# A change to a kernel

A Trainium2 kernel in Tile for eight cores. Each change is traced through the code before it is run; then its result is given, and at the end why.

## The inputs

From the reference program:

~~~python
D_MODEL = 2048
BATCH = 1
SEQ = 512
DEPTH = 1
CHUNK = 64
N_META = 16
PAD_LEAD = CHUNK - N_META
EPS = 1e-6
SSD_HEADS = 32
SSD_HEAD_DIM = 64
D_SSD = SSD_HEADS * SSD_HEAD_DIM
SSD_GROUPS = 8
SSD_HEADS_PER_GROUP = SSD_HEADS // SSD_GROUPS
D_STATE = 128
CONV_WIDTH = 4
D_CONV = D_SSD + 2 * SSD_GROUPS * D_STATE
ATT_Q_HEADS = 16
ATT_KV_HEADS = 4
ATT_REP = ATT_Q_HEADS // ATT_KV_HEADS
ATT_HEAD_DIM = 64
D_ATT = ATT_Q_HEADS * ATT_HEAD_DIM
D_KV = ATT_KV_HEADS * ATT_HEAD_DIM
WINDOW = 128
WINDOW_CHUNKS = WINDOW // CHUNK
BAND = (WINDOW_CHUNKS + 1) * CHUNK
ROPE_THETA = 10000.0
D_MIX = D_SSD + D_ATT
D_IN_PROJ = D_SSD + D_CONV + SSD_HEADS + D_ATT + 2 * D_KV + D_ATT
kernel_name = "hymba_ssd_swa_sink_streaming_layer"
_drawn_inputs = setup_float32
def setup_float32(seed: int = 0) -> dict:
    key = jax.random.key(0)
    ks = jax.random.split(key, 14)
    f32 = jnp.float32
    x = jax.random.normal(ks[0], (BATCH, SEQ, D_MODEL), f32)
    meta_tokens = jax.random.normal(ks[1], (N_META, D_MODEL), f32)
    norm_pre_w = 1.0 + 0.01 * jax.random.normal(ks[2], (DEPTH, D_MODEL), f32)
    w_in = jax.random.normal(ks[3], (DEPTH, D_MODEL, D_IN_PROJ), f32) * D_MODEL ** -0.5
    conv_w = jax.random.normal(ks[4], (DEPTH, CONV_WIDTH, D_CONV), f32) * CONV_WIDTH ** -0.5
    conv_b = 0.02 * jax.random.normal(ks[5], (DEPTH, D_CONV), f32)
    dt0 = jnp.exp(jax.random.uniform(ks[6], (DEPTH, SSD_HEADS), f32,
                                     minval=math.log(1e-3), maxval=math.log(1e-1)))
    dt_bias = dt0 + jnp.log(-jnp.expm1(-dt0))
    a_log = jnp.log(jax.random.uniform(ks[7], (DEPTH, SSD_HEADS), f32, minval=1.0, maxval=16.0))
    d_skip = 1.0 + 0.01 * jax.random.normal(ks[8], (DEPTH, SSD_HEADS), f32)
    ssd_norm_w = 1.0 + 0.01 * jax.random.normal(ks[9], (DEPTH, D_SSD), f32)
    attn_sinks = 0.5 * jax.random.normal(ks[10], (DEPTH, ATT_Q_HEADS), f32)
    w_out = jax.random.normal(ks[11], (DEPTH, D_MIX, D_MODEL), f32) * D_MIX ** -0.5
    norm_post_w = 1.0 + 0.01 * jax.random.normal(ks[12], (DEPTH, D_MODEL), f32)
    return {"x": x, "meta_tokens": meta_tokens, "norm_pre_w": norm_pre_w, "w_in": w_in,
            "conv_w": conv_w, "conv_b": conv_b, "dt_bias": dt_bias, "a_log": a_log,
            "d_skip": d_skip, "ssd_norm_w": ssd_norm_w, "attn_sinks": attn_sinks,
            "w_out": w_out, "norm_post_w": norm_post_w}
def setup_float32(seed=0):
    import zlib
    import numpy as np
    out = dict(_drawn_inputs(seed))
    spreads = {}
    factors = {'norm_pre_w': 5.152,
     'd_skip': 64.0,
     'ssd_norm_w': 63.424,
     'attn_sinks': 8.0,
     'norm_post_w': 46.9,
     'conv_b': 8.0}
    for name, (base, spread) in spreads.items():
        noise = np.random.default_rng([zlib.crc32(name.encode()), seed]).standard_normal(out[name].shape)
        drawn = base * np.exp(spread * noise) if base else spread * noise
        out[name] = __import__('jax').numpy.asarray(drawn.astype(out[name].dtype))
    for name, factor in factors.items():
        out[name] = (out[name] * factor).astype(out[name].dtype)
    return out
def setup_inputs():
    return {k: jnp.asarray(v).astype(jnp.bfloat16) for k, v in setup_float32(0).items()}
~~~

## The kernel

This version passes the check below. Lines that stand in the diff are not repeated here, as marked.

~~~python
import ml_dtypes
import numpy as np
import concourse.bass as bass
from concourse import mybir
F32 = mybir.dt.float32
BF = mybir.dt.bfloat16
ACTF = mybir.ActivationFunctionType
ALU = mybir.AluOpType
AX = mybir.AxisListType
EPS = 1e-6
NK = 16
NT = 4
META = 16
SEQ = 512
TOK = SEQ + META
C_Z, C_XS, C_B, C_C, C_DT, C_Q, C_K, C_V, C_G = 0, 2048, 4096, 5120, 6144, 6176, 7200, 7456, 7712
def input_shard_spec():
    eight = ("core_a", "core_b", "hbm")
    return {
        "dt_bias": (None, eight),
        "a_log": (None, eight),
        "d_skip": (None, eight),
        "attn_sinks": (None, eight),
        "ssd_norm_w": (None, eight),
    }
def _constants():
    p = np.arange(128)
    ident = np.eye(128)
    triu = (p[:, None] <= p[None, :]).astype(np.float64)
    strict = (p[:, None] > p[None, :]).astype(np.float64)
    key = np.arange(256)[None, :]
    late = (p >= 64)[:, None]
    bad0 = ((key >= 16) & (key < 128)) | (~late & (key >= 192))
    bad = (~late & (key >= 192)) | (late & (key < 64))
    mask0, mask = np.where(bad0, -30000.0, 0.0), np.where(bad, -30000.0, 0.0)
# ... lines 36 to 45 stand in the diff
    for t in range(NT):
        pos[:, t] = META + 128 * t + p
# ... lines 48 to 113 stand in the diff
    for lo, n, col in ((C_B - 2048, 128, 0), (C_C - 2048, 128, 128), (0, 256, 256)):
        G.dma_start(out=rows[0:4, col:col + n], in_=cvw[:, bass.ds(lo + pidg * n, n)])
        G.dma_start(out=rows[4:5, col:col + n], in_=cvb[:, bass.ds(lo + pidg * n, n)])
    G.dma_start(out=rows[5:6, 256:512], in_=ins["ssd_norm_w"][:, :])
    small = sb.tile([128, 16], BF, name="small")
    G.dma_start(out=small[:, 0:4], in_=ins["dt_bias"][:, :].partition_broadcast(128))
# ... lines 120 to 143 stand in the diff
    G.memset(onesb[:], 1.0)
    kt = sb.tile([128, 128 + SEQ], BF, name="kt")
    G.memset(kt[:, 0:128], 0.0)
    qt = [sb.tile([128, SEQ], BF, name=f"qt{h}") for h in range(2)]
    G.memset(qt[0][64:128, :], 0.0)
    G.memset(qt[1][0:64, :], 0.0)
# ... lines 150 to 156 stand in the diff
    def bank(tag, shape, dt=F32):
        return ps.tile(shape, dt, name=tag, tag=tag, bufs={"tp": 2, "acc": 3, "s": 3}[tag])
    nw = sb.tile([128, 16], F32, name="nw")
    pw = sb.tile([128, 4, 6], F32, name="pw")
    hnT = sb.tile([128, NK, TOK], BF, name="hnT")
# ... lines 162 to 168 stand in the diff
        T.transpose(p[:], nw_rows[:], ident[0:16, 0:16])
        V.tensor_copy(nw[:], p[:])
    def setup_params():
        p = bank("tp", [128, 4, 6], BF)
# ... lines 173 to 178 stand in the diff
        col = 128 * t
        for half in range(2):
            p = bank("tp", [128, 8, 128], BF)
            for j in range(8):
                k = 8 * half + j
                T.transpose(p[:, j, 0:n], src[:, 128 * k:128 * k + 128], ident[0:n, 0:n])
# ... lines 185 to 191 stand in the diff
    rec = [sb.tile([128, 2048], BF, name=f"rec{t}") for t in range(NT)]
    junk, junk2 = rec[2], rec[3]
    scrap = sb.tile([128, 512], BF, name="scrap")
    def sumsq(t):
        n = 128 if t < NT else META
        src = xt[t] if t < NT else xm
        if t % 2 == 0:
            act(junk[0:n, :], src[:], ACTF.Square, accum_out=ss[0:n, t:t + 1])
# ... lines 200 to 236 stand in the diff
    dAhf = sb.tile([128, 5, 4], F32, name="dAhf")
    dAlf = sb.tile([128, 5, 4], F32, name="dAlf")
    ecd = sb.tile([128, 2, 5, 4], F32, name="ecd")
    negsink = sb.tile([128, 2], F32, name="negsink")
    sink = sb.tile([128, 2], F32, name="sink")
    dsk = sb.tile([128, 2, 128], BF, name="dsk")
    rbc = sb.tile([128, TOK], F32, name="rbc")
    def dt_batch():
        tmp = [sb.tile([128, 5, 4], F32, name=f"dtt{i}") for i in range(4)]
        aneg = sb.tile([128, 4], F32, name="aneg")
        act(aneg[:], small[:, 4:8], ACTF.Exp)
        bc = lambda ap: ap.unsqueeze(1).broadcast_to([128, 5, 4])
        V.tensor_tensor(tmp[0][:], dtr[:], bc(small[:, 0:4]), ALU.add)
        V.scalar_tensor_tensor(tmp[1][:], tmp[0][:], -1.0, tmp[0][:], ALU.mult, ALU.max)
        act(tmp[2][:], tmp[1][:], ACTF.Exp, scale=-1.0)
        act(tmp[3][:], tmp[2][:], ACTF.Ln, bias=1.0)
        V.scalar_tensor_tensor(dt[:], tmp[0][:], 0.0, tmp[3][:], ALU.max, ALU.add)
        dA = sb.tile([128, 5, 4], F32, name="dA")
        V.scalar_tensor_tensor(dA[:], dt[:], -1.0, bc(aneg[:]), ALU.mult, ALU.mult)
        V.tensor_copy(dAh[:], dA[:])
        V.tensor_tensor(dAl[:], dA[:], dAh[:], ALU.subtract)
        V.tensor_copy(dAhf[:], dAh[:])
        V.tensor_copy(dAlf[:], dAl[:])
        V.tensor_copy(sink[:], small[:, 12:14])
        V.tensor_scalar(negsink[:], small[:, 12:14], -1.0, None, ALU.mult)
        for a in range(2):
            V.tensor_tensor(
                dsk[:, a, :].rearrange("p (r c) -> p r c", r=2),
                ident[:].rearrange("p (r c) -> p r c", r=2),
                small[:, 8 + 2 * a:10 + 2 * a].unsqueeze(2).broadcast_to([128, 2, 64]),
                ALU.mult,
            )
    def cums():
        p = bank("s", [128, 2, 5, 4])
        fl = lambda a: a.rearrange("p t r -> p (t r)")
        for i, m in enumerate((triu, onesb[:])):
            T.matmul(p[:, i].rearrange("p t r -> p (t r)"), m, fl(dAh[:]), start=True, stop=False)
            T.matmul(p[:, i].rearrange("p t r -> p (t r)"), m, fl(dAl[:]), start=False, stop=True)
        act(ecd[:], p[:], ACTF.Exp)
    def rstd_bc():
        p = bank("s", [128, SEQ])
        pm = bank("s", [128, META])
        for t in range(5):
            n = 128 if t < NT else META
            d = wk.tile([128, 128], F32, name="diag")
            V.tensor_scalar(d[0:n, 0:n], ident[0:n, 0:n], rstd[0:n, t:t + 1], None, ALU.mult)
            dst = p[:, 128 * t:128 * t + 128] if t < NT else pm[:]
            T.matmul(dst, ones[0:n, :], d[0:n, 0:n], start=True, stop=True)
        V.tensor_copy(rbc[:, 0:SEQ], p[:])
        V.tensor_copy(rbc[:, SEQ:TOK], pm[:])
    xb = [sb.tile([128, TOK], BF, name=f"xb{c}") for c in range(4)]
    def project_x(c):
        p = bank("acc", [128, SEQ])
        pm = bank("s", [128, META])
        for k in range(NK):
            w = wx[:, k, 128 * c:128 * c + 128]
            T.matmul(p[:], w, hnT[:, k, 0:SEQ], start=k == 0, stop=k == NK - 1)
            T.matmul(pm[:], w, hnT[:, k, SEQ:TOK], start=k == 0, stop=k == NK - 1)
            if k % 4 == 3 and k != NK - 1:
                yield
        V.tensor_tensor(u[c][:, 3:19], pm[:], rbc[:, SEQ:TOK], ALU.mult)
        V.tensor_tensor(u[c][:, 19:3 + TOK], p[:], rbc[:, 0:SEQ], ALU.mult)
        v = wk.tile([128, TOK], F32, name="cv")
        act(v[:], u[c][:, 0:TOK], ACTF.Identity, scale=pw[:, c, 0:1], bias=pw[:, c, 4:5])
# ... lines 301 to 312 stand in the diff
        p = bank("tp", [128, 2, 128], BF)
        if t < NT:
            T.transpose(p[:, 0, :], qkb[t][:, 0:128], ident[:])
        T.transpose(p[:, 1, 0:n], qkb[t][0:n, 128:256], ident[0:n, 0:n])
        if t < NT:
            c = slice(128 * t, 128 * t + 128)
            S.copy(qt[0][0:64, c], p[0:64, 0, :])
            S.copy(qt[1][64:128, c], p[64:128, 0, :])
            V.tensor_copy(kt[:, 128 + 128 * t:256 + 128 * t], p[:, 1, :])
        else:
            V.tensor_copy(kt[:, 0:n], p[:, 1, 0:n])
    def att2(t):
        p = bank("s", [128, 2, 256])
        m = mask0 if t == 0 else mask
        for h in range(2):
            T.matmul(p[:, h, :], qt[h][:, 128 * t:128 * t + 128], kt[:, 128 * t:128 * t + 256], start=True, stop=False)
            T.matmul(p[:, h, :], ident[:], m, start=False, stop=True)
        mx = wk.tile([128, 2], F32, name="mx")
        V.tensor_reduce(mx[:], p[:], AX.X, ALU.max)
        nm = wk.tile([128, 2], F32, name="nm")
        V.scalar_tensor_tensor(nm[:], mx[:], -0.125, negsink[:], ALU.mult, ALU.min)
        pe = wk.tile([128, 2, 256], BF, name="pe")
        rs = wk.tile([128, 2], F32, name="rs")
        for h in range(2):
            act(pe[:, h, :], p[:, h, :], ACTF.Exp, scale=0.125, bias=nm[:, h:h + 1], accum_out=rs[:, h:h + 1])
        es = wk.tile([128, 2], F32, name="es")
        V.tensor_tensor(es[:], sink[:], nm[:], ALU.add)
        act(es[:], es[:], ACTF.Exp)
        V.tensor_tensor(rs[:], rs[:], es[:], ALU.add)
        rd = wk.tile([128, 2], F32, name="rd", bufs=4)
        V.reciprocal(rd[:], rs[:])
        st["att", t] = pe, rd
    def att3(t):
        pe, rd = st["att", t]
        p = bank("tp", [128, 4, 128], BF)
        for h in range(2):
            for i in range(2):
                T.transpose(p[:, 2 * h + i, :], pe[:, h, 128 * i:128 * i + 128], ident[:])
        pt = wk.tile([128, 4, 128], BF, name="pt")
        S.copy(pt[:], p[:])
        st["pt", t] = pt
    def att4(t):
        _, rd = st["att", t]
        pt = st["pt", t]
        p = bank("s", [128, 2, 64])
        for h in range(2):
# ... lines 359 to 377 stand in the diff
    def seg(t):
# ... lines 379 to 385 stand in the diff
        act(E[t][:], p[:], ACTF.Exp)
    bx = lambda ap, n=128: ap.unsqueeze(2).broadcast_to([n, 4, 64])
    def ssd_meta():
        n = META
        rh = wk.tile([128, 2, 4], BF, name="mrh")
        p = bank("s", [128, 4])
        T.matmul(p[0:n, :], strict[0:n, 0:n], dAh[0:n, 4, :], start=True, stop=False)
        T.matmul(p[0:n, :], strict[0:n, 0:n], dAl[0:n, 4, :], start=False, stop=True)
        de = wk.tile([128, 4], F32, name="mde")
        act(de[0:n, :], p[0:n, :], ACTF.Exp)
        V.tensor_tensor(de[0:n, :], de[0:n, :], dt[0:n, 4, :], ALU.mult)
        q = bank("tp", [128, 3, 128], BF)
        for i, c in enumerate((2, 3, 0)):
            T.transpose(q[0:n, i, :], xb[c][:, 0:n], ident[:])
        xd = wk.tile([128, 256], BF, name="mxd")
        V.tensor_tensor(xd[0:n, :].rearrange("p (r c) -> p r c", r=4), q[0:n, 0:2, :].rearrange("p a (r c) -> p (a r) c", r=2), bx(de[0:n, :], n), ALU.mult)
        bt = wk.tile([128, 128], BF, name="mbt")
        V.tensor_copy(bt[0:n, :], q[0:n, 2, :])
        p2 = bank("s", [128, 256])
        T.matmul(p2[:], bt[0:n, :], xd[0:n, :], start=True, stop=True)
        V.tensor_copy(hst[0][:].rearrange("p r c -> p (r c)"), p2[:])
        S.copy(hsb[0][:], p2[:])
    def ssd1(t):
        lo = META + 128 * t
        q = bank("tp", [128, 3, 128], BF)
        for i, c in enumerate((2, 3, 0)):
            T.transpose(q[:, i, :], xb[c][:, lo:lo + 128], ident[:])
        xd = wk.tile([128, 256], BF, name="xd")
        V.tensor_tensor(xd[:].rearrange("p (r c) -> p r c", r=4), q[:, 0:2, :].rearrange("p a (r c) -> p (a r) c", r=2), bx(dt[:, t, :]), ALU.mult)
        bt = wk.tile([128, 128], BF, name="bt")
        S.copy(bt[:], q[:, 2, :])
        xe = wk.tile([128, 256], BF, name="xe")
        V.tensor_tensor(xe[:].rearrange("p (r c) -> p r c", r=4), xd[:].rearrange("p (r c) -> p r c", r=4), E[t][:, :, 127:128].broadcast_to([128, 4, 64]), ALU.mult)
        p = bank("s", [128, 128])
        T.matmul(p[:], xb[0][:, lo:lo + 128], xb[1][:, lo:lo + 128], start=True, stop=True)
        cb = wk.tile([128, 128], BF, name="cb")
        V.tensor_tensor(cb[:], p[:], triu, ALU.mult)
        M = wk.tile([128, 4, 128], BF, name="M")
        V.tensor_tensor(M[:], E[t][:], cb[:].unsqueeze(1).broadcast_to([128, 4, 128]), ALU.mult)
        st["ssd", t] = xd, bt, xe, M
    def ssd2(t):
        lo = META + 128 * t
        xd, bt, xe, M = st["ssd", t]
        p = bank("s", [128, 2, 256])
        for a in range(2):
            T.matmul(p[:, 0, 128 * a:128 * a + 128], xb[2 + a][:, lo:lo + 128], dsk[:, a, :], start=True, stop=False, skip_group_check=True)
            for r in (2 * a, 2 * a + 1):
                T.matmul(p[:, 0, 64 * r:64 * r + 64], M[:, r, :], xd[:, 64 * r:64 * r + 64], start=False, stop=True, skip_group_check=True)
        T.matmul(p[:, 1, :], xb[1][:, lo:lo + 128], hsb[t][:], start=True, stop=True, skip_group_check=True)
        if t < NT - 1:
            p2 = bank("s", [128, 256])
            T.matmul(p2[:], bt[:], xe[:], start=True, stop=True)
            G.tensor_tensor(hst[t + 1][:], hst[t][:], bx(ecd[:, 1, t, :]), ALU.mult)
            V.tensor_tensor(hst[t + 1][:], hst[t + 1][:], p2[:].rearrange("p (r c) -> p r c", r=4), ALU.add)
            V.tensor_copy(hsb[t + 1][:], hst[t + 1][:].rearrange("p r c -> p (r c)"))
        y = wk.tile([128, 256], F32, name="y")
# ... lines 442 to 459 stand in the diff
        for i in range(2):
            V.tensor_scalar(mixT[t][:, i, :], q[:, i, :], pw[:, 2 + i, 5:6], None, ALU.mult)
        S.copy(mixT[t][:, 2, :], q[:, 2, :])
    fin = [sb.tile([128, 256], BF, name=f"fin{t}") for t in range(NT)]
    gat = xt
    same = sb.tile([128, 128], F32, name="same")
    def out_proj(t, cc):
        part = wk.tile([128, 2048], BF, name="part")
        for c in range(4):
            p = bank("acc", [128, 512])
            for k in range(3):
                T.matmul(p[:], mixT[t][:, k, :], wo[:, k, 512 * c:512 * c + 512], start=k == 0, stop=k == 2)
            dst = part[:, 512 * c:512 * c + 512]
            if c % 2 == 0:
                S.copy(dst, p[:])
            else:
                V.tensor_copy(dst, p[:])
        inc = cc.remote_dma_broadcast_einops(rec[t][:], part[:], remote_sem=cc.sems[t], rearrange="R (S j) c -> S (R j) c")
        cc.wait_inc(cc.sems[t], 16, acquire=[rec[t][:]])
    def finish(t, cc):
        p = bank("s", [128, 256])
        for g in range(8):
            T.matmul(p[:], sel[:, g, :], rec[t][:, 256 * g:256 * g + 256], start=g == 0, stop=g == 7)
        s2 = wk.tile([128, 2], F32, name="s2")
# ... lines 484 to 553 stand in the diff
            finish(3, cc)
~~~

## The check

Each version is built for the chip and then run in the instruction-level simulator with its race detector on. The run must end, and the outputs must be finite and agree with the reference within bounds. A version can fail by a data race, a semaphore race, a deadlock, NaN or inf, wrong values, a read of memory that it has not written, or a refusal by the build. The simulator fills memory that was never written with NaN and refuses most reads of bytes that still belong to an earlier tile. Tile gives a tile its slot at its first write; tiles of one tag take their slots in the order in which the code first writes them, while other ready work may be reordered; a deadlock over slots is found when the kernel is built. The race detector takes semaphore waits and drains, with what follows from them, as order. Queue order serves between TensorE's matmuls and transposes, except in the row-tile case below; on another engine it does not order a compute instruction's write after an earlier compute instruction's read, whatever the distance. It also counts as data races, when nothing orders them, two engines on one PSUM bank and 32-partition quadrant, reads included; two matmuls from different row tiles of one tiling mode into one bank and quadrant; and two Pool instructions in which different Q7 cores both read or both write the same 16 partitions, the cores being counted from each operand's start partition. A wait on an engine's compute instruction covers its earlier compute instructions. Most reads of SBUF or PSUM bytes last written under another tensor's name are refused, padding included.

## Change 1, to the kernel above

~~~diff
--- before.py
+++ after.py
@@ -36,10 +36,12 @@
     sel = np.zeros((128, 8, 128))
     for g in range(8):
         for q in range(128):
-            sel[q, g, g * 16 + q % 16] = 1.0
-    same = (p[:, None] % 16 == p[None, :] % 16).astype(np.float64)
-    early = np.concatenate([ident], 1)
-    late_c = np.concatenate([triu, strict, mask0, mask, sel.reshape(128, -1), same], 1)
+            sel[q, g, (q % 16) * 8 + g] = 1.0
+    same = (p[:, None] // 8 == p[None, :] // 8).astype(np.float64)
+    pick = np.zeros((128, 128))
+    pick[:8] = p[None, :] % 8 == np.arange(8)[:, None]
+    one = np.concatenate([triu, strict, mask0, mask], 1)
+    two = np.concatenate([sel.reshape(128, -1), same, pick], 1)
     half = 32
     inv = 10000.0 ** (-np.arange(half) / half)
     pos = np.zeros((128, 5))
@@ -48,66 +50,79 @@
     pos[:, 4] = p
     ang = pos[:, :, None] * inv[None, None, :]
     cos, sin = np.cos(ang), np.sin(ang)
-    rope = np.concatenate([cos, cos, -sin, sin], 2)
-    return (
-        early.astype(ml_dtypes.bfloat16),
-        late_c.astype(ml_dtypes.bfloat16),
-        rope.reshape(128, -1).astype(np.float32),
-    )
+    rope = np.concatenate([cos, -sin, sin], 2)
+    b = ml_dtypes.bfloat16
+    return ident.astype(b), one.astype(b), two.astype(b), rope.reshape(128, -1).astype(np.float32)
 def kernel(tc, ins, outs):
     nc = tc.nc
     out = outs[0]
-    early_np, late_np, rope_np = _constants()
-    d_early = nc.inline_tensor(early_np, name="k_early")
-    d_late = nc.inline_tensor(late_np, name="k_late")
-    d_rope = nc.inline_tensor(rope_np, name="k_rope")
+    consts = [nc.inline_tensor(a, name=f"k_const{i}") for i, a in enumerate(_constants())]
     with (
         tc.sbuf_pool(name="sb", bufs=1) as sb,
         tc.sbuf_pool(name="wk", bufs=2) as wk,
         tc.psum_pool(name="ps", bufs=1) as ps,
     ):
-        _body(tc, nc, ins, out, d_early, d_late, d_rope, sb, wk, ps)
-def _body(tc, nc, ins, out, d_early, d_late, d_rope, sb, wk, ps):
+        _body(tc, nc, ins, out, consts, sb, wk, ps)
+def _body(tc, nc, ins, out, consts, sb, wk, ps):
+    d_ident, d_one, d_two, d_rope = consts
     V, S, G, T = nc.vector, nc.scalar, nc.gpsimd, nc.tensor
     act = S.activation
-    S.preload_act_table_set("natural_log_exp_and_others")
+    S.preload_act_table_set("exp_and_others")
     x = ins["x"][0]
     w_in = ins["w_in"][0].rearrange("(k p) c -> p k c", p=128)
     w_out = ins["w_out"][0]
+    load = nc.sync.dma_start
     ident = sb.tile([128, 128], BF, name="ident")
-    S.dma_start(out=ident[:], in_=d_early[:, :])
+    S.dma_start(out=ident[:], in_=d_ident[:, :])
     nw_rows = sb.tile([16, 128], BF, name="nw_rows")
     S.dma_start(out=nw_rows[:], in_=ins["norm_pre_w"][0].rearrange("(k p) -> k p", p=128))
-    xt = []
-    for t in range(NT):
-        one = sb.tile([128, 2048], BF, name=f"x{t}")
-        S.dma_start(out=one[:], in_=x[128 * t:128 * t + 128, :])
-        xt.append(one)
+    xt = [sb.tile([128, 2048], BF, name=f"x{t}") for t in range(NT)]
     xm = sb.tile([META, 2048], BF, name="xm")
-    S.dma_start(out=xm[:], in_=ins["meta_tokens"][:, :])
+    def load_x(t):
+        load(out=xt[t][:], in_=x[128 * t:128 * t + 128, :])
+    wz = sb.tile([128, NK, 256], BF, name="wz")
+    wx = sb.tile([128, NK, 512], BF, name="wx")
+    wdt = sb.tile([128, NK, 4], BF, name="wdt")
+    wq = sb.tile([128, NK, 384], BF, name="wq")
+    wo = sb.tile([128, 3, 2048], BF, name="wo")
+    xres = sb.tile([128, NT, 256], BF, name="xres")
+    one = sb.tile([128, 768], BF, name="one")
+    two = sb.tile([128, 1280], BF, name="two")
+    rope = sb.tile([128, 5, 96], F32, name="rope")
+    load_x(0)
     pid = nc.sync.partition_id()
     pidg = nc.gpsimd.partition_id()
-    wq = sb.tile([128, NK, 260], BF, name="wq")
-    for h in range(2):
-        ks = slice(8 * h, 8 * h + 8)
-        nc.sync.dma_start(out=wq[:, ks, 0:128], in_=w_in[:, ks, bass.ds(C_Q + pid * 128, 128)])
-        nc.sync.dma_start(out=wq[:, ks, 128:192], in_=w_in[:, ks, bass.ds(C_K + (pid // 2) * 64, 64)])
-        nc.sync.dma_start(out=wq[:, ks, 192:256], in_=w_in[:, ks, bass.ds(C_V + (pid // 2) * 64, 64)])
-        nc.sync.dma_start(out=wq[:, ks, 256:260], in_=w_in[:, ks, bass.ds(C_DT + pid * 4, 4)])
-    wx = sb.tile([128, NK, 512], BF, name="wx")
-    nc.sync.dma_start(out=wx[:, :, 0:128], in_=w_in[:, :, bass.ds(C_B + pid * 128, 128)])
-    nc.sync.dma_start(out=wx[:, :, 128:256], in_=w_in[:, :, bass.ds(C_C + pid * 128, 128)])
-    nc.sync.dma_start(out=wx[:, :, 256:512], in_=w_in[:, :, bass.ds(C_XS + pid * 256, 256)])
-    wz = sb.tile([128, NK, 384], BF, name="wz")
-    nc.sync.dma_start(out=wz[:, :, 0:256], in_=w_in[:, :, bass.ds(C_Z + pid * 256, 256)])
-    nc.sync.dma_start(out=wz[:, :, 256:384], in_=w_in[:, :, bass.ds(C_G + pid * 128, 128)])
-    wo = sb.tile([128, 3, 2048], BF, name="wo")
-    nc.sync.dma_start(out=wo[:, 0:2, :], in_=w_out[bass.ds(pid * 256, 256), :].rearrange("(k p) c -> p k c", p=128))
-    nc.sync.dma_start(out=wo[:, 2, :], in_=w_out[bass.ds(2048 + pid * 128, 128), :])
-    xres = sb.tile([128, NT, 256], BF, name="xres")
-    for t in range(NT):
-        for g in range(8):
-            pass
+    def load_w(dst, col, n, unit, who=None):
+        who = pid if who is None else who
+        load(out=dst, in_=w_in[:, unit, bass.ds(col + who * n, n)])
+    ha, hb, al = slice(0, 8), slice(8, 16), slice(0, 16)
+    load_w(wz[:, ha, :], C_Z, 256, ha)
+    load_x(1)
+    load_w(wz[:, hb, :], C_Z, 256, hb)
+    load_x(2)
+    load_x(3)
+    load(out=xm[:], in_=ins["meta_tokens"][:, :])
+    load_w(wx[:, ha, 256:512], C_XS, 256, ha)
+    load_w(wx[:, hb, 256:512], C_XS, 256, hb)
+    load_w(wdt[:], C_DT, 4, al)
+    load(out=one[:], in_=d_one[:, :])
+    load_w(wx[:, :, 0:128], C_B, 128, al)
+    load_w(wx[:, :, 128:256], C_C, 128, al)
+    load_w(wq[:, :, 256:320], C_K, 64, al, pid // 2)
+    load_w(wq[:, :, 320:384], C_V, 64, al, pid // 2)
+    load_w(wq[:, :, 0:128], C_Q, 128, al)
+    load(out=rope[:], in_=d_rope[:, :].rearrange("p (t c) -> p t c", t=5))
+    load_w(wq[:, :, 128:256], C_G, 128, al)
+    load(out=wo[:, 0:2, :], in_=w_out[bass.ds(pid * 256, 256), :].rearrange("(k p) c -> p k c", p=128))
+    load(out=wo[:, 2, :], in_=w_out[bass.ds(2048 + pid * 128, 128), :])
+    load(out=two[:], in_=d_two[:, :])
+    load(
+        out=xres[:],
+        in_=x.rearrange("(t r j) (g c) -> r (j g) t c", t=NT, r=8, g=8)[bass.ds(pid, 1)].rearrange("r p t c -> (r p) t c"),
+    )
+    triu, strict = one[:, 0:128], one[:, 128:256]
+    mask0, mask = one[:, 256:512], one[:, 512:768]
+    sel = two[:, 0:1024].rearrange("p (g c) -> p g c", g=8)
     rows = sb.tile([6, 512], BF, name="rows")
     G.memset(rows[:], 0.0)
     cvw, cvb = ins["conv_w"][0], ins["conv_b"]
@@ -120,24 +135,15 @@
     G.dma_start(out=small[:, 4:8], in_=ins["a_log"][:, :].partition_broadcast(128))
     G.dma_start(out=small[:, 8:12], in_=ins["d_skip"][:, :].partition_broadcast(128))
     G.dma_start(out=small[:, 12:14], in_=ins["attn_sinks"][:, :].partition_broadcast(128))
-    late = sb.tile([128, 128 * 15], BF, name="late")
-    G.dma_start(out=late[:], in_=d_late[:, :])
-    triu, strict = late[:, 0:128], late[:, 128:256]
-    mask0, mask = late[:, 256:512], late[:, 512:768]
-    sel = late[:, 768:1792].rearrange("p (g c) -> p g c", g=8)
-    same_bf = late[:, 1792:1920]
-    rope = sb.tile([128, 5, 128], F32, name="rope")
-    G.dma_start(out=rope[:], in_=d_rope[:, :].rearrange("p (t c) -> p t c", t=5))
-    wpost = sb.tile([128, 256], BF, name="wpost")
-    npw = ins["norm_post_w"][0].rearrange("(g c) -> g c", g=8)
-    for g in range(8):
-        G.dma_start(out=wpost[16 * g:16 * g + 16, :], in_=npw[g:g + 1, :].partition_broadcast(16))
-        G.dma_start(
-            out=xres[16 * g:16 * g + 16, :, :],
-            in_=x[:, 256 * g:256 * g + 256].rearrange("(t r j) c -> r j t c", t=NT, r=8)[bass.ds(pidg, 1)].rearrange("r j t c -> (r j) t c"),
-        )
-    eps = sb.tile([128, 1], F32, name="eps")
-    G.memset(eps[:], EPS)
+    wp_rows = sb.tile([8, 256], BF, name="wp_rows")
+    G.dma_start(out=wp_rows[:], in_=ins["norm_post_w"][0].rearrange("(g c) -> g c", g=8))
+    wpost = sb.tile([128, 256], F32, name="wpost")
+    mhalf = sb.tile([128, 8], F32, name="mhalf")
+    G.memset(mhalf[:], -0.5)
+    def rsqrt(dst, src, scale):
+        n, m = src.shape
+        V.tensor_scalar(dst, src, scale, EPS, ALU.mult, ALU.add)
+        G.tensor_tensor(dst, dst, mhalf[0:n, 0:m], ALU.pow)
     ones = sb.tile([128, 128], F32, name="ones")
     G.memset(ones[:], 1.0)
     onesb = sb.tile([128, 128], BF, name="onesb")
@@ -150,7 +156,6 @@
     vt = sb.tile([128, 5, 64], BF, name="vt")
     G.memset(vt[:, 0, :], 0.0)
     dtr = sb.tile([128, 5, 4], F32, name="dtr")
-    G.memset(dtr[:], 0.0)
     u = [sb.tile([128, 3 + TOK], F32, name=f"u{c}") for c in range(4)]
     for c in range(4):
         G.memset(u[c][:, 0:3], 0.0)
@@ -162,7 +167,6 @@
     ss = sb.tile([128, 5], F32, name="ss")
     rstd = sb.tile([128, 5], F32, name="rstd")
     hr = sb.tile([128, 5], F32, name="hr")
-    lnt = sb.tile([128, 5], F32, name="lnt")
     G.memset(ss[:], 1.0)
     def setup_nw():
         p = bank("tp", [128, 16], BF)
@@ -173,6 +177,7 @@
         for c in range(4):
             T.transpose(p[:, c, :], rows[:, 128 * c:128 * c + 128], ident[0:6, 0:6])
         V.tensor_copy(pw[:], p[:])
+        V.tensor_scalar(pw[:, :, 0:5], p[:, :, 0:5], 0.5, None, ALU.mult)
     def transpose_x(t):
         n = 128 if t < NT else META
         src = xt[t] if t < NT else xm
@@ -185,7 +190,7 @@
             for j in range(8):
                 k = 8 * half + j
                 dst = hnT[:, k, col:col + n]
-                if j % 5 in (0, 2, 4):
+                if j % 2 == 0:
                     act(dst, p[:, j, 0:n], ACTF.Copy, scale=nw[:, k:k + 1])
                 else:
                     V.tensor_scalar(dst, p[:, j, 0:n], nw[:, k:k + 1], None, ALU.mult)
@@ -200,37 +205,56 @@
         else:
             V.scalar_tensor_tensor(junk2[0:n, :], src[:], 1.0, src[:], ALU.mult, ALU.mult, accum_out=ss[0:n, t:t + 1])
         c = slice(t, t + 1)
-        act(lnt[0:n, c], ss[0:n, c], ACTF.Ln, scale=1.0 / 2048, bias=eps[0:n, :])
-        act(rstd[0:n, c], lnt[0:n, c], ACTF.Exp, scale=-0.5)
-    qkb = {}
+        rsqrt(rstd[0:n, c], ss[0:n, c], 1.0 / 2048)
+        V.tensor_scalar(hr[0:n, c], rstd[0:n, c], 0.5, None, ALU.mult)
+    qkb, gate = {}, {}
+    mix = [sb.tile([128, 3, 128], BF, name=f"mix{t}") for t in range(NT)]
     def project_q(t):
         n = 128 if t < NT else META
-        lo = 0 if t < NT else 128
-        p = bank("acc", [128, 260])
+        lo = 0 if t < NT else 256
+        p = bank("acc", [128, 384])
         for k in range(NK):
-            T.matmul(p[0:n, lo:260], hnT[:, k, 128 * t:128 * t + n], wq[:, k, lo:260], start=k == 0, stop=k == NK - 1)
-        s = wk.tile([128, 260], F32, name="qs")
-        act(s[0:n, lo:260], p[0:n, lo:260], ACTF.Copy, scale=rstd[0:n, t:t + 1])
+            T.matmul(p[0:n, lo:384], hnT[:, k, 128 * t:128 * t + n], wq[:, k, lo:384], start=k == 0, stop=k == NK - 1)
+            if t < NT and k in (5, 10):
+                yield
         slot = t + 1 if t < NT else 0
-        G.tensor_copy(vt[0:n, slot, :], s[0:n, 192:256])
-        G.tensor_copy(dtr[0:n, t, :], s[0:n, 256:260])
+        s = wk.tile([128, 3, 64], F32, name="qs")
+        act(s[0:n, 2, :], p[0:n, 256:320], ACTF.Copy, scale=rstd[0:n, t:t + 1])
+        if t < NT:
+            act(s[0:n, 0:2, :].rearrange("p a c -> p (a c)"), p[0:n, 0:128], ACTF.Copy, scale=rstd[0:n, t:t + 1])
+        V.tensor_scalar(vt[0:n, slot, :], p[0:n, 320:384], rstd[0:n, t:t + 1], None, ALU.mult)
         h0 = 0 if t < NT else 2
-        q3 = s[0:n, 0:192].rearrange("p (h e d) -> p h e d", h=3, e=2)[:, h0:3]
         nh = 3 - h0
+        q3 = s[0:n].rearrange("p h (e d) -> p h e d", e=2)[:, h0:3]
         a = wk.tile([128, 3, 2, 32], F32, name="ra")
         b = wk.tile([128, 3, 2, 32], F32, name="rb")
-        r = rope[0:n, t, :].rearrange("p (f d) -> p f d", f=4)
+        r = rope[0:n, t, :].rearrange("p (f d) -> p f d", f=3)
         bc = lambda ap: ap.unsqueeze(1).broadcast_to([n, nh, 32])
         for e in range(2):
             G.tensor_tensor(a[0:n, h0:3, e, :], q3[:, :, e, :], bc(r[:, 0, :]), ALU.mult)
-            G.tensor_tensor(b[0:n, h0:3, e, :], q3[:, :, 1 - e, :], bc(r[:, 2 + e, :]), ALU.mult)
-        o = wk.tile([128, 256], BF, name="qkb", bufs=5)
-        if t < NT:
-            V.tensor_tensor(o[0:n, 0:192], a[0:n].rearrange("p h e d -> p (h e d)"), b[0:n].rearrange("p h e d -> p (h e d)"), ALU.add)
-        else:
-            V.tensor_tensor(o[0:n, 128:192], a[0:n, 2].rearrange("p e d -> p (e d)"), b[0:n, 2].rearrange("p e d -> p (e d)"), ALU.add)
+            G.tensor_tensor(b[0:n, h0:3, e, :], q3[:, :, 1 - e, :], bc(r[:, 1 + e, :]), ALU.mult)
+        o = wk.tile([128, 256], BF, name="qkb", bufs=3)
+        fl = lambda w: w[0:n].rearrange("p h e d -> p (h e d)")[:, 64 * h0:192]
+        V.tensor_tensor(o[0:n, 64 * h0:192], fl(a), fl(b), ALU.add)
         V.tensor_copy(o[0:n, 192:256], o[0:n, 128:192])
         qkb[t] = o
+        if t < NT:
+            th = wk.tile([128, 128], F32, name="gth")
+            act(th[:], p[:, 128:256], ACTF.Tanh, scale=hr[:, t:t + 1])
+            gs = wk.tile([128, 128], F32, name="ggs")
+            act(gs[:], p[:, 128:256], ACTF.Copy, scale=hr[:, t:t + 1])
+            gt = wk.tile([128, 128], F32, name="ggt", bufs=3)
+            V.scalar_tensor_tensor(gt[:], th[:], 1.0, gs[:], ALU.add, ALU.mult)
+            gate[t] = gt
+        yield
+    def project_dt():
+        p = bank("s", [128, 5, 4])
+        V.memset(p[:, 4, :], 0.0)
+        for t in range(5):
+            n = 128 if t < NT else META
+            for k in range(NK):
+                T.matmul(p[0:n, t, :], hnT[:, k, 128 * t:128 * t + n], wdt[:, k, :], start=k == 0, stop=k == NK - 1, skip_group_check=True)
+        V.tensor_tensor(dtr[:], p[:], rstd[:].unsqueeze(2).broadcast_to([128, 5, 4]), ALU.mult)
     dt = sb.tile([128, 5, 4], F32, name="dt")
     dAh = sb.tile([128, 5, 4], BF, name="dAh")
     dAl = sb.tile([128, 5, 4], BF, name="dAl")
@@ -301,12 +325,9 @@
         for i in range(1, 4):
             V.scalar_tensor_tensor(v[:], u[c][:, i:i + TOK], pw[:, c, i:i + 1], v[:], ALU.mult, ALU.add)
         e = wk.tile([128, TOK], F32, name="ce", bufs=1)
-        act(e[:], v[:], ACTF.Exp, scale=-1.0)
-        V.tensor_scalar(e[:], e[:], 1.0, None, ALU.add)
-        V.reciprocal(e[:], e[:])
-        V.tensor_tensor(xb[c][:], v[:], e[:], ALU.mult)
+        act(e[:], v[:], ACTF.Tanh)
+        V.scalar_tensor_tensor(xb[c][:], e[:], 1.0, v[:], ALU.add, ALU.mult)
         yield
-    att = sb.tile([128, NT, 128], F32, name="att")
     st = {}
     def att1(t):
         n = 128 if t < NT else META
@@ -359,19 +380,17 @@
             for i in range(2):
                 T.matmul(p[:, h, :], pt[:, 2 * h + i, :], vt[:, t + i, :], start=i == 0, stop=i == 1)
         for h in range(2):
-            V.tensor_scalar(att[:, t, 64 * h:64 * h + 64], p[:, h, :], rd[:, h:h + 1], None, ALU.mult)
-    zg = sb.tile([128, NT, 384], F32, name="zg")
+            V.scalar_tensor_tensor(mix[t][:, 2, 64 * h:64 * h + 64], p[:, h, :], rd[:, h:h + 1], gate[t][:, 64 * h:64 * h + 64], ALU.mult, ALU.mult)
+    zg = sb.tile([128, NT, 256], F32, name="zg")
     def project_z(t):
-        p = bank("acc", [128, 384])
+        p = bank("acc", [128, 256])
         for k in range(NK):
             T.matmul(p[:], hnT[:, k, 128 * t:128 * t + 128], wz[:, k, :], start=k == 0, stop=k == NK - 1)
-        s = wk.tile([128, 384], F32, name="zs")
-        act(s[:], p[:], ACTF.Copy, scale=rstd[:, t:t + 1])
-        e = wk.tile([128, 384], F32, name="ze")
-        act(e[:], s[:], ACTF.Exp, scale=-1.0)
-        V.tensor_scalar(e[:], e[:], 1.0, None, ALU.add)
-        V.reciprocal(e[:], e[:])
-        V.tensor_tensor(zg[:, t, :], s[:], e[:], ALU.mult)
+        zs = wk.tile([128, 256], F32, name="zs")
+        act(zs[:], p[:], ACTF.Copy, scale=hr[:, t:t + 1])
+        th = wk.tile([128, 256], F32, name="zth")
+        act(th[:], p[:], ACTF.Tanh, scale=hr[:, t:t + 1])
+        V.scalar_tensor_tensor(zg[:, t, :], th[:], 1.0, zs[:], ALU.add, ALU.mult)
     E = [sb.tile([128, 4, 128], BF, name=f"E{t}") for t in range(NT)]
     hst = [sb.tile([128, 4, 64], F32, name=f"h{t}") for t in range(NT)]
     hsb = [sb.tile([128, 256], BF, name=f"hb{t}") for t in range(NT)]
@@ -379,7 +398,7 @@
         rh = [wk.tile([128, 4, 128], BF, name=f"seg{i}") for i in range(2)]
         for i, d in enumerate((dAhf, dAlf)):
             for r in range(4):
-                V.tensor_scalar(rh[i][:, r, :], triu, d[:, t, r:r + 1], None, ALU.mult)
+                G.tensor_scalar(rh[i][:, r, :], triu, d[:, t, r:r + 1], None, ALU.mult)
         p = bank("s", [128, 4, 128])
         for i in range(2):
             T.matmul(p[:].rearrange("p r l -> p (r l)"), strict, rh[i][:].rearrange("p r l -> p (r l)"), start=i == 0, stop=i == 1)
@@ -442,18 +461,14 @@
         y4 = y[:].rearrange("p (r c) -> p r c", r=4)
         V.tensor_tensor(y4, p[:, 1, :].rearrange("p (r c) -> p r c", r=4), bx(ecd[:, 0, t, :]), ALU.mult)
         V.tensor_tensor(y[:], y[:], p[:, 0, :], ALU.add)
-        V.tensor_tensor(y[:], y[:], zg[:, t, 0:256], ALU.mult)
+        V.tensor_tensor(y[:], y[:], zg[:, t, :], ALU.mult)
         s1 = wk.tile([128, 2], F32, name="s1")
         act(scrap[:, 0:256], y[:], ACTF.Square, accum_out=s1[:, 0:1])
-        act(s1[:, 1:2], s1[:, 0:1], ACTF.Ln, scale=1.0 / 256, bias=eps[:])
-        act(s1[:, 1:2], s1[:, 1:2], ACTF.Exp, scale=-0.5)
-        mx = wk.tile([128, 3, 128], BF, name="mix")
-        V.tensor_scalar(mx[:, 0:2, :].rearrange("p a c -> p (a c)"), y[:], s1[:, 1:2], None, ALU.mult)
-        V.tensor_tensor(mx[:, 2, :], att[:, t, :], zg[:, t, 256:384], ALU.mult)
-        st["mix", t] = mx
+        rsqrt(s1[:, 1:2], s1[:, 0:1], 1.0 / 256)
+        V.tensor_scalar(mix[t][:, 0:2, :].rearrange("p a c -> p (a c)"), y[:], s1[:, 1:2], None, ALU.mult)
     mixT = [sb.tile([128, 3, 128], BF, name=f"mixT{t}") for t in range(NT)]
     def ssd3(t):
-        mx = st["mix", t]
+        mx = mix[t]
         q = bank("tp", [128, 3, 128], BF)
         for i in range(3):
             T.transpose(q[:, i, :], mx[:, i, :], ident[:])
@@ -484,70 +499,75 @@
         act(scrap[:, 256:512], p[:], ACTF.Square, accum_out=s2[:, 0:1])
         p1 = bank("s", [128, 1])
         T.matmul(p1[:], same[:], s2[:, 0:1], start=True, stop=True)
-        act(s2[:, 1:2], p1[:], ACTF.Ln, scale=1.0 / 2048, bias=eps[:])
-        act(s2[:, 1:2], s2[:, 1:2], ACTF.Exp, scale=-0.5)
+        rsqrt(s2[:, 1:2], p1[:], 1.0 / 2048)
         o = wk.tile([128, 256], F32, name="o")
         V.scalar_tensor_tensor(o[:], p[:], s2[:, 1:2], wpost[:], ALU.mult, ALU.mult)
         V.tensor_tensor(fin[t][:], o[:], xres[:, t, :], ALU.add)
-        cc.remote_dma_broadcast_einops(gat[t][:], fin[t][:], remote_sem=cc.sems[4 + t], repeat="R (g j) c -> S (R j) (g c)", sizes={"g": 8})
+        cc.remote_dma_broadcast_einops(gat[t][:], fin[t][:], remote_sem=cc.sems[4 + t], repeat="R (j g) c -> S (R j) (g c)", sizes={"g": 8})
         cc.wait_inc(cc.sems[4 + t], 16, acquire=[gat[t][:]])
         nc.sync.dma_start(out=out[0, 128 * t:128 * t + 128, :], in_=gat[t][:])
+    def setup_post():
+        p = bank("s", [128, 256])
+        T.matmul(p[:], two[0:8, 1152:1280], wp_rows[:], start=True, stop=True)
+        S.copy(wpost[:], p[:])
+        V.tensor_copy(same[:], two[:, 1024:1152])
+    def weave(gen, pieces):
+        for _ in gen:
+            if pieces:
+                for f in pieces.pop(0):
+                    f()
+    def P(f, *a):
+        return lambda: f(*a)
     with tc.manual_schedule(engines={mybir.EngineType.PE}):
         setup_nw()
-        for t in range(5):
-            sumsq(t)
         transpose_x(0)
+        sumsq(0)
         transpose_x(1)
-        project_q(0)
+        sumsq(1)
+        project_z(0)
         transpose_x(2)
-        project_q(1)
+        sumsq(2)
+        project_z(1)
         transpose_x(3)
-        project_q(2)
+        sumsq(3)
+        project_z(2)
         transpose_x(4)
-        project_q(3)
-        project_q(4)
+        sumsq(4)
+        project_z(3)
         setup_params()
-        V.tensor_copy(same[:], same_bf)
-        dt_batch()
         rstd_bc()
         with tc.collective(
             replica_groups=[list(range(8))],
             shared_outs=[r[:] for r in rec] + [g[:] for g in gat],
             sems=8,
         ) as cc:
-            pieces = [
-                lambda: att1(4), lambda: (att1(0), cums()), lambda: (att1(1), att2(0)), lambda: (seg(0), att1(2)),
-                lambda: (att2(1), att3(0)), lambda: att1(3), lambda: (att4(0), att2(2)), lambda: (att3(1), seg(1)),
-                lambda: (att2(3), att4(1)), lambda: att3(2), lambda: seg(2), lambda: (att3(3), att4(2)),
-                lambda: seg(3), lambda: att4(3),
-            ]
-            for c in range(4):
-                for _ in project_x(c):
-                    if pieces:
-                        pieces.pop(0)()
-            while pieces:
-                pieces.pop(0)()
-            project_z(0)
-            ssd_meta()
-            ssd1(0)
-            project_z(1)
-            ssd2(0)
-            ssd1(1)
-            project_z(2)
+            weave(project_x(2), [])
+            weave(project_x(3), [[P(project_dt)], [P(dt_batch)]])
+            weave(project_x(0), [[], [P(cums)], [P(seg, 0)], [P(seg, 1)]])
+            weave(project_x(1), [[], [P(seg, 2)], [P(seg, 3)]])
+            weave(project_q(4), [])
+            weave(project_q(0), [[], [P(att1, 4)], [P(ssd_meta)]])
+            weave(project_q(1), [[P(ssd1, 0)], [P(att1, 0)], [P(att2, 0)]])
+            weave(project_q(2), [[P(ssd2, 0), P(ssd1, 1)], [P(att1, 1), P(att3, 0)], [P(att2, 1), P(att4, 0)]])
             ssd2(1)
             ssd3(0)
             ssd1(2)
-            project_z(3)
+            weave(project_q(3), [[P(att1, 2), P(att3, 1)], [P(att2, 2), P(ssd2, 2)], [P(att4, 1), P(ssd1, 3)]])
             out_proj(0, cc)
+            att1(3)
+            att3(2)
             ssd3(1)
-            ssd2(2)
-            ssd1(3)
+            ssd2(3)
+            att2(3)
             out_proj(1, cc)
+            att4(2)
+            att3(3)
             ssd3(2)
-            ssd2(3)
+            setup_post()
             out_proj(2, cc)
+            att4(3)
+            ssd3(3)
             finish(0, cc)
-            ssd3(3)
             out_proj(3, cc)
             finish(1, cc)
             finish(2, cc)
~~~

### Trace

1. Hunks in order.
   - Constants: `sel`, `same`, `pick`, rope of 96 columns; `one` is 768 columns, `two` 1280.
   - Loads: all large ones go to the sync queue; `wz` 256 wide, `wq` 384, new `wdt`; `xres` by one DMA.
   - Pool setup: `wp_rows`, `wpost` F32, `mhalf`, `rsqrt`. The memset of `dtr` and the `lnt` and `eps` tiles go.
   - `pw` columns 0:5 halved; copy parity in `transpose_x`.
   - `sumsq`: `rsqrt` into `rstd`, then `hr`.
   - `project_q` is a generator and makes `gate`; new `project_dt` on tag "s".
   - Conv and z gates by Tanh; `mix` moves to `sb`; `seg` moves to Pool.
   - `finish`: new row order (j g); `setup_post`; a new PE order through `weave`.

2. Constants and row order. `sel[q, g, (q % 16) * 8 + g]` sends rec row q = 16R + j to output partition 8j + g, summing over R. `same` groups by p // 8, which is one j over its eight g. `pick[:8]` gives row g where p % 8 == g, so `wpost` partition 8j + g holds slice g. In `xres`, j steps 2048 elements and g steps 256; 8 × 256 = 2048, so (j g) merges into one step. The send pattern "R (j g) c" uses the same order. The slices `two[:, 1024:1152]` and `two[0:8, 1152:1280]` match the concatenation. Values agree.

3. Gates. Does halving break the conv? With taps and bias halved, v is half the preactivation, and (tanh(v) + 1)·v is SiLU of the whole. `pw[:, :, 0:5]` leaves column 5, the norm weight, whole. For z, `hr` = rstd/2 serves both Tanh and `zs`; the same holds for the attention gate. Rope indices 0, 1 and 2 are cos, -sin, sin, matching `r[:, 1 + e, :]`. These are right.

4. Legality. `rsqrt` in `finish` reads `p1` in PSUM on Vector and writes `s2` in SBUF; Pool then sees SBUF only. `seg` on Pool reads `triu` and an F32 pointer scalar from SBUF and writes SBUF. `att4` takes one tensor from PSUM and `gate` from SBUF. Whether Pool's `ALU.pow` is accepted, the Trainium skill does not say; nothing printed refuses it.

5. `project_dt`, bank "s", shape [128, 5, 4] F32, 80 bytes. `V.memset(p[:, 4, :], 0.0)` covers column group 4 on all partitions. For t = 0, sixteen matmuls, k = 0 starting, write `p[0:128, 0, :]`; t = 2 likewise; t = 4 writes `p[0:16, 4, :]`. The groups run one after another, so a later start clearing bits over the bank does no harm: the Trainium skill's PSUM page says that only bits are cleared, and bytes that a matmul does not write keep their data. Partitions 16 to 127 of column 4 therefore hold the zeros. The PSUM operand is fully written.

6. The other operand of the same step: `V.tensor_tensor(dtr[:], p[:], rstd[:].unsqueeze(2).broadcast_to([128, 5, 4]), ALU.mult)`. It reads `rstd` on 128 partitions and 5 columns. Who writes `rstd[16:128, 4]`? The writer is `rsqrt(rstd[0:n, c], ss[0:n, c], 1.0 / 2048)` with `n = 128 if t < NT else META`.
   - t = 0: `rstd[0:128, 0]`.
   - t = 2: `rstd[0:128, 2]`.
   - t = 4: n = 16, so `rstd[0:16, 4]`.
   
   Inside `rsqrt`, both the Vector and the Pool line write `dst` only. The memset nearby is `G.memset(ss[:], 1.0)`, which covers `ss`, not `rstd`. No other printed line writes `rstd`. So 112 partitions of column 4 are read without ever having been written.

7. Did the old code avoid that? It wrote `dtr[0:n, t, :]` after `G.memset(dtr[:], 0.0)`, and `project_q` and `rstd_bc` use `rstd[0:n, ...]`. The change removes that memset and widens the read. The PSUM zeros do not help, since 0 × NaN is NaN.

8. Where does the NaN go? `dtr[16:128, 4, :]` enters `dt_batch` whole: `tmp`, `dt`, `dA`, `dAh`, `dAl`. `cums` contracts over all 128 partitions with `fl(dAh[:])`, so group 4 of both halves of `p` becomes NaN, then `ecd[:, :, 4, :]`. Is that used? `ssd2` reads `ecd[:, 0, t, :]` and `ecd[:, 1, t, :]` for t at most 3, and `ssd_meta` reads `dAh[0:n, 4, :]` and `dt[0:n, 4, :]` with n = 16. The NaN thus stays out of the output. The fault is the read itself and NaN on the way, not a wrong result.

9. Slots. "acc" has 3 slots and only one generator runs at a time. In `project_x`, `pm` holds one "s" slot while `project_dt`, `cums` or `seg` takes another, each drained by its own copy or Exp. `ssd2(0)` takes `p` and `p2`, within 3. `qkb` has 3 slots: q(4), q(0), q(1); q(2) reuses q(4)'s, whose reader `att1(4)` came in q(0); q(3) reuses q(0)'s, read by `att1(0)` in q(1). `gate` has 3: `gate[3]` needs `gate[0]` free, and `att4(0)` is in q(2). No cycle appears.

10. wk pairs. `xd`, `bt`, `xe`, `M`: `ssd1(2)` follows `ssd2(0)` and `ssd2(1)`; `ssd1(3)` follows `ssd2(2)`. `pe`: `att2(2)` follows `att3(0)` and `att3(1)`; `att2(3)` follows `att3(2)`. `part` is released by its send, as earlier. Each closes on the order of the calls.

11. Data before use. `project_x` runs in the order 2, 3, 0, 1, and the first reader of `xb`, `ssd_meta`, comes in `project_q(0)`. `dt_batch` runs in `project_x(3)`, before `cums` and `seg`. `att2(0)` needs `kt` from `att1(4)` and `att1(0)`, both earlier. `setup_post` precedes `finish(0)`. `hr[:, t]` is read for t < 4 only, where n = 128.

12. Space. `wz` loses 4096 bytes while `wq` and `wdt` gain 4096; `att` (2048) and half a kibibyte of rope go, `zg` loses 2048; `mix`, the gate tiles and `wpost` add less than what goes. Growth is not positive.

13. Weighing. The one fault met is the full read of `rstd` in `project_dt`, certain on every schedule because no instruction writes `rstd[16:128, 4]`. It comes early, inside `project_x(3)`, before any exchange. The forecast is failure as a read of memory never written; the same bytes appear as NaN in `dtr`, so a report in terms of NaN is the nearest alternative. A pass remains possible only if NaN in unused values goes unremarked.

Verdict before the run: it reads memory that it has not written, or goes out of bounds (chance of passing: 12 in 100).

### Result

The version read memory that it had not written, or went out of bounds.

~~~text
concourse.bass_interp.WorkerFailure: Worker process crashed during simulation: 1 (exit code 1), 2 (exit code 1), 3 (exit code 1), 4 (exit code 1), 5 (exit code 1), 6 (exit code 1), 7 (exit code 1), 8 (exit code 1)
Worker 1 raised RuntimeError: Attempt to read data for sbuf tensor rstd_192 (id: 42) accessed memory that's partially uninitialized
(The other workers' errors are in this exception's `raised`, and on stderr.)
~~~

## Trying a fix

Step 6 found this. `rstd_192` in the message is the tile `rstd`, whose rows 16 to 127 of column 4 stay unwritten when `project_dt` reads all 128 partitions. A memset of the whole tile before the `rsqrt` calls supplies finite values there.

~~~diff
--- before.py
+++ after.py
@@ -169,4 +169,5 @@
     hr = sb.tile([128, 5], F32, name="hr")
     G.memset(ss[:], 1.0)
+    G.memset(rstd[:], 1.0)
     def setup_nw():
         p = bank("tp", [128, 16], BF)
~~~

The memset precedes every `rsqrt` write, so `project_dt` reads a full tile and the 112 padding rows become 0 × 1 = 0, as in the old `dtr`. It takes no new tile, slot or PSUM bank, and Tile orders the later writes after it. The remaining risk is a second fault that the early stop hid, in the new weave, the Pool work or the exchange; steps 9 to 11 found none. Chance of passing: 77 in 100.

The patched version passed the check.

The run confirms that writing `rstd` whole before the `rsqrt` calls removes the fault; the patched version was not run on a chip. The patch cures the fault and gives up no part of the change. Since no output uses the 112 rows, it changes no output value; it makes the read one of written memory. It adds one small Pool write that the writes of `rstd` follow. Another place to mend is `project_dt`, by scaling only rows `0:n` of column 4 and clearing the rest of `dtr`.

## Why change 1 failed

The rule is that a Vector instruction's read of unwritten SBUF memory is refused, whether or not its values are used. It comes from the check and the message. Before the change, the memset of `dtr` and writes limited to `0:n` kept these lines inside it.

From the code, only the checker objects: stale bytes would reach only values that no output uses.

The trace in hindsight. Step 6 decided it, and step 8 correctly kept the values out of the output.

Step 12 is false in "half a kibibyte of rope": 5 × 32 × 4 is 640 bytes. The items it lists do not carry its sum: `att`, rope and `zg` free 4736 bytes, while `mix` (net), gate tiles and `wpost` add 5632. `qs`, `qkb`, `zs` and `ze` free 3616 more, against about 800 that the split constants, `wp_rows` and `mhalf` add, so its conclusion stands.

Step 9 is inexact in "its own copy or Exp": `project_dt` drains its bank by the `tensor_tensor` multiply into `dtr`. That still frees the slot, so the count of slots is unaffected.

Step 4 left Pool's `ALU.pow` open; the patched version passing shows that build and simulator accept it, not that a chip does.

To carry over. When a per-slice write of `0:n` rows becomes one full-tile operation and a memset of the result goes, check that every operand, not only the PSUM one, is written on all the partitions read.
